# A change to a kernel

A Trainium2 kernel in raw Bass. Each change is traced through the code before it is run; then its result is given, and at the end why.

## The inputs

From the reference program:

~~~python
D_MODEL = 1024
BATCH = 1
SEQ = 256
DEPTH = 2
HEAD_DIM = 64
N_HEADS_DIFF = 4
N_HEADS_FOX = 4
N_HEADS_SB = 4
N_HEADS_DSA = 4
N_IDX_HEADS = 8
IDX_DIM = 64
TOPK_MAX = 256
ROPE_THETA = 500000.0
ROPE_DIM = HEAD_DIM // 4
Q_BLOCK = 128
D_FF = 2816
N_BRANCH = 4
NORM_EPS = 1e-6
SUBLN_EPS = 1e-5
W_DIFF = N_HEADS_DIFF * 2 * HEAD_DIM
W_FOX = N_HEADS_FOX * HEAD_DIM
W_SB = N_HEADS_SB * HEAD_DIM
W_DSA = N_HEADS_DSA * HEAD_DIM
IN_SPLITS = (
    W_DIFF, W_DIFF, W_DIFF,
    W_FOX, W_FOX, W_FOX, N_HEADS_FOX,
    W_SB, W_SB, W_SB,
    W_DSA, W_DSA, W_DSA, N_IDX_HEADS * IDX_DIM, IDX_DIM, N_IDX_HEADS,
)
IN_WIDTH = sum(IN_SPLITS)
DEPTH_2 = 1
CTX_LEN = 256
GRID_W = 64
H_A = 4
DK_A = 128
DV_A = 128
C_A = H_A * DV_A
SHORT_CONV = 5
CHUNK = 64
H_B = 8
N_B = 64
C_B = H_B * N_B
LORA_W = 64
LORA_A = 64
LORA_G = 128
A_COLS = 4 * C_A + 4 * H_A
B_COLS = 3 * C_B + 2 * LORA_W + 2 * LORA_A + LORA_G
IN_COLS = A_COLS + B_COLS + 2 * D_MODEL
N_GROUPS = 4
TOP_K = 2
def setup_inputs(seed=0):
    out = dict(first_inputs(seed))
    for name, value in second_inputs(seed + 1).items():
        if name != "x":
            out[name + "_2"] = value
    return out
def setup_inputs(seed=0):
    import zlib
    import numpy as np
    out = dict(_drawn_inputs(seed))
    spreads = {}
    factors = {'ffn1_norm': 3.379,
     'mix_norm': 2.924,
     'lam_q2': 7.79,
     'lam_k2': 3.192,
     'diff_gain': 5.582,
     'b_gate': 8.0,
     'ffn2_norm': 4.225,
     'ada_b_2': 5.162,
     'norm_mix_g_2': 3.646,
     'gdn_a_log_2': 3.123,
     'gdn_onorm_g_2': 7.61,
     'rwkv_w2_2': 6.528,
     'rwkv_a0_2': 8.0,
     'rwkv_k_k_2': 35.024,
     'rwkv_k_a_2': 4.048,
     'rwkv_lnx_g_2': 64.0,
     'rwkv_lnx_b_2': 64.0,
     'router_grp_b_2': 200.0,
     'router_exp_b_2': 56.832,
     'c_ctx_2': 4.399,
     'norm_ffn_g_2': 8.0,
     'router_grp_2': 4.484,
     'router_exp_2': 4.494,
     'moe_w_gate_2': 4.345,
     'moe_w_up_2': 4.003,
     'moe_w_down_2': 4.021}
    for name, (base, spread) in spreads.items():
        noise = np.random.default_rng([zlib.crc32(name.encode()), seed]).standard_normal(out[name].shape)
        drawn = base * np.exp(spread * noise) if base else spread * noise
        out[name] = __import__('jax').numpy.asarray(drawn.astype(out[name].dtype))
    for name, factor in factors.items():
        out[name] = (out[name] * factor).astype(out[name].dtype)
    return out
~~~

## The kernel

This version passes the check below. Parts that the changes do not touch are left out, as marked.

~~~python
import math
from contextlib import ExitStack
import numpy as np
import concourse.bass as bass
from concourse import mybir
F32 = mybir.dt.float32
F32R = mybir.dt.float32r
I32 = mybir.dt.int32
ALU = mybir.AluOpType
ACT = mybir.ActivationFunctionType
AXX = mybir.AxisListType.X
T = 256
# ... lines 13 to 21 left out
C_CAUS, C_SBM = 768, 1152
# ... lines 23 to 70 left out
class Counts:
# ... lines 72 to 79 left out
    def did(self, name, *key, by=1):
        count = SHARED.get(name, name)
        self.n[count] = self.n.get(count, 0) + by
        self.value[(name, *key)] = self.n[count]
        return self.sem(name), by
    def at(self, name, *key):
        return self.sem(name), self.known[(name, *key)] if self.known else 1
# ... lines 87 to 91 left out
    def wait_ge(self, sem, value):
        if self.seen.get(id(sem), 0) < value:
            self.engine.wait_ge(sem, value)
            self.seen[id(sem)] = value
NL = 2
NSLOT = 3
SEG = dict(aq=0, ak=512, av=1024, bq=1536, bk=1792, bv=2048, bf=2304, cq=2308, ck=2564, cv=2820,
           dq=3076, dk=3332, dv=3588, diq=3844, diq2=4132, dik=4356, diw=4420)
GROUPS = [(0, 512), (512, 1024), (1024, 1536), (1536, 2048), (2048, 2308), (2308, 2820),
          (2820, 3332), (3332, 3844), (3844, 4132), (4132, 4428)]
V_SEGS = [("av", 512, 0), ("bv", 256, 512), ("cv", 256, 768), ("dv", 256, 1024)]
K_SEGS = [("aq", 512, 0), ("ak", 512, 512), ("bq", 256, 1024), ("bk", 256, 1280), ("bf", 4, 1536),
          ("cq", 256, 1540), ("ck", 256, 1796), ("dq", 256, 2052), ("dk", 256, 2308),
          ("diq", 512, 2564), ("dik", 64, 3076), ("diw", 8, 3140)]
NK = 3148
AT = {n: a for n, _, a in V_SEGS + K_SEGS}
AT["diq2"] = AT["diq"] + 288
ISV = {n for n, _, _ in V_SEGS}
TILES = dict(aq=0, ak=4, bq=8, bk=10, cq=12, ck=14, dq=16, dk=18, diq=20, dik=24)
R_CV, R_MU, R_A0, R_KK, R_KA, R_RK, R_NM, R_NF, R_FG = (128 + r for r in (0, 60, 75, 83, 87, 91, 95, 103, 111))
ROWS2 = [("gdn_conv_2", 60), ("rwkv_mu_2", 15), ("rwkv_a0_2", 8), ("rwkv_k_k_2", 4), ("rwkv_k_a_2", 4),
         ("rwkv_r_k_2", 4), ("norm_mix_g_2", 8), ("norm_ffn_g_2", 8), ("final_norm_g_2", 8)]
R_AB, R_C, R_CC = 256, 304, 312
ROWS3 = [("ada_b_2", 48), ("c_2", 8), ("c_ctx_2", 8)]
A_Z, A_AB, B_0, G_0 = 1536, 2048, 2064, 3984
R_F1, R_MX, R_F2, R_FN, R_BG, R_DG = 0, 16, 32, 48, 56, 120
ROWS1 = [("ffn1_norm", 16), ("mix_norm", 16), ("ffn2_norm", 16), ("final_norm", 8), ("b_gate", 64),
         ("diff_gain", 2)]
BASE = 16512
SCRATCH = 1024
O_SPARE = (SCRATCH - 16384) // 4
O_CST, O_RB, O_XT, O_H, O_VEC, O_SM = 0, 3912, 16200, 18248, 22344, 22728
STAGE = 24024
X_HIGH, X_LOW, W_HIGH, W_LOW = (STAGE + x for x in (12800, 14848, 16896, 23040))
def attention_order():
    order, count = [], {"gate": 0, "third": 0, "run": 0}
    last = dict(a=3, b=3, c=3, d=3, score=16, normalise=2)
    def gates(n):
        for _ in range(n):
            for what, most in (("gate", 32), ("third", KD)):
                if count[what] < most:
                    order.append((what, count[what], 0))
                    count[what] += 1
                    break
    def run(units, most, per, beside):
        live, todo = [], list(units)
        beside = [[beside, 0, 0]]
        while live or todo or beside:
            if todo and len(live) + len(todo[0]) <= most:
                live += [[*unit, 0] for unit in todo.pop(0)]
            for lane in (live, beside):
                for u in list(lane):
                    order.append(tuple(u))
                    u[2] += 1
                    if u[2] > last[u[0]]:
                        lane.remove(u)
            count["run"] += 1
            gates(per[count["run"] % len(per)])
    def pairs(kind):
        return [[(kind, h), (kind, h + 1)] for h in (0, 2)]
    run(pairs("c") + [[("a", h)] for h in range(4)] + pairs("b"), 4, (1, 1, 2), "score")
    done = count["run"] + 1
    run(pairs("d"), 4, (0,) * done + (2, 2, 2, 2, 2, 3, 1, 2), "normalise")
    gates(32 + KD)
    return order
def attention_buffers(order):
    e, p, ne, np_, held, turned = {}, {}, 0, 0, [None] * 8, [None] * 8
    def take(table, ring, n, key, free):
        table[key] = n % 8, ring[n % 8]
        ring[n % 8] = free
        return n + 1
# ... lines 163 to 174 stand in the diff
            np_ = take(p, turned, np_, (kind, h), ("weighed", kind, h))
    return e, p
def program(nc, A, out, known):
    stack = ExitStack()
    with stack:
        counts = Counts(nc, stack, known)
        did, at, upto = counts.did, counts.at, counts.upto
        PE, DV, AC, PO, SP = (Queue(x) for x in (nc.tensor, nc.vector, nc.scalar, nc.gpsimd, nc.sync))
        V, S, P, M = nc.vector, nc.scalar, nc.gpsimd, nc.tensor
        def sb(name, col, shape, dt=F32):
            return nc.alloc_sbuf_tensor_at(name, [128, *shape], dt, offset=BASE + 4 * col)[:]
        CST = sb("CST", O_CST, [NC])
        RB = sb("RB", O_RB, [NSLOT, 4096])
        XT = sb("XT", O_XT, [KD, T])
        H = sb("H", O_H, [2, KD * T])
        VEC = sb("VEC", O_VEC, [3, 128])
        SM = sb("SM", O_SM, [1300])
        HA = H[:, 0, :].rearrange("p (k n) -> p k n", k=KD)
        HB = H[:, 1, :].rearrange("p (k n) -> p k n", k=KD)
        RST = SM[:, 144:400]
        EPS = SM[:, 400:402]
        PS = [stack.enter_context(nc.psum_tensor(f"ps{i}", [128, 512], F32))[:] for i in range(8)]
        bank_at, bank_free, bank_of = {}, [()] * 8, {}
        every_bank = tuple(range(8))
        def bank(product, *readers, among=every_bank):
            n = bank_at.get(among, 0)
            b = among[n % len(among)]
            bank_at[among] = n + 1
            for mark in bank_free[b]:
                PE.wait_ge(*at(*mark))
            bank_free[b] = readers
            bank_of[product] = b
            return PS[b]
        def ps_of(*product):
            return PS[bank_of[product]]
        def view(tensor, col, *dims):
            n = int(np.prod(dims))
            v = tensor[:, col:col + n]
            if len(dims) == 1:
                return v
            names = "abcd"[:len(dims)]
            return v.rearrange(f"p ({' '.join(names)}) -> p {' '.join(names)}",
                               **{c: d for c, d in zip(names[1:], dims[1:])})
        def cst(col, n=128):
            return CST[:, col:col + n]
        ident, ones = cst(C_ID), cst(C_ONE)
        def vec(r):
            return VEC[:, r // 128, r % 128:r % 128 + 1]
        def vec8(r):
            return VEC[:, r // 128, r % 128:r % 128 + 8]
        def mm(o, lhsT, rhs, start, stop):
            return M.matmul(o, lhsT, rhs, start=start, stop=stop, skip_group_check=True)
        def mm3(o, w, x, start, stop):
            (wh, wl), (xh, xl) = w, x
            mm(o, wl, xh, start, False)
            mm(o, wh, xl, False, False)
            return mm(o, wh, xh, False, stop)
        def rows(x):
            return x.rearrange("(k p) n -> p k n", p=128)
        def everyone(*marks):
            for x in (PE, DV, AC, PO):
# ... lines 236 to 238 left out
        def job(key, fill, free, slot=None):
            job_no[key] = len(jobs)
# ... lines 241 to 243 left out
            jobs.append((fill, free, slot))
# ... lines 245 to 329 left out
        slots = [RB[:, i, :] for i in range(NSLOT)] + [sb(f"EX{i}", STAGE + c, [4096]) for i, c in enumerate(
            (13568, 17664, 21760, 9472, 4736))] + [sb("EX5", O_H, [4096]), sb("EX6", O_SPARE, [4096])]
# ... lines 332 to 334 left out
        def slot_of(*key):
            return slots[jobs[job_no[key]][2]]
        def landed(*key):
            return at(f"ring{jobs[job_no[key]][2]}", job_no[key])
        sent, holder, in_halves = [0], {}, [0, 0]
        def load_halves(first, last):
            for half in range(2):
                for j in range(first, last):
# ... lines 343 to 346 left out
                    for i, (dst, src) in enumerate(parts):
                        nc.sync.dma_start(dst, src).then_inc(*did(f"ring{slot}", j, len(parts) * half + i, by=16))
                    if half:
                        did(f"ring{slot}", j, by=0)
            sent[0] = last
        def load_ring(upto_job):
            while sent[0] < upto_job:
# ... lines 354 to 357 left out
                fill, free, slot = jobs[j]
# ... lines 359 to 365 left out
                for i, (dst, src) in enumerate(parts):
                    if i and one_by_one_from <= j < one_by_one_to:
                        SP.wait_ge(*at(f"ring{slot}", j, i - 1))
                    nc.sync.dma_start(dst, src).then_inc(*did(f"ring{slot}", j, i, by=16))
                did(f"ring{slot}", j, by=0)
                sent[0] += 1
        class Stream:
# ... lines 373 to 379 left out
            def high(self, upto_half):
                while self.high_at < min(upto_half, len(self.halves)):
                    h = self.high_at
                    mark, (key, _, _, of, _) = self.halves[h]
                    AC.wait_ge(*landed(*key))
                    if h >= self.n:
                        AC.wait_ge(*at(*self.halves[h - self.n][1][4]))
                    S.activation(self.pair(h)[0], of(slot_of(*key)), ACT.Copy).then_inc(*did("high", *mark))
                    self.high_at += 1
            def low(self, upto_half):
                while self.low_at < min(upto_half, len(self.halves)):
                    h = self.low_at
                    mark, (key, _, _, of, _) = self.halves[h]
                    hi, lo = self.pair(h)
                    DV.wait_ge(*at("high", *mark))
                    V.tensor_tensor(lo, of(slot_of(*key)), hi.bitcast(F32), ALU.subtract).then_inc(*did("low", *mark))
# ... lines 396 to 410 left out
        def stream(name):
            return Stream(sb("wh" + name, W_HIGH, [3, 2048], F32R), sb("wl" + name, W_LOW, [3, 2048], F32R))
        XN = sb("XN", STAGE, [2, DM])
        LATER = H[:, 1, 1024:2048]
        VR = [sb("VR", STAGE + 2048, [128]), LATER[:, 0:128], LATER[:, 128:256]]
# ... lines 416 to 435 left out
        n_rows = [sum(n for _, n in table) for table in ROWS]
# ... lines 437 to 491 left out
            V.tensor_copy(VEC[:, 0, 0:n_rows[0]], ps_of("turned", "vec", 0)[:, 0:n_rows[0]]).then_inc(*did("vec", 0))
# ... lines 493 to 512 left out
                V.tensor_copy(VEC[:, v, 0:n_rows[v]], ps_of("turned", "vec", v)[:, 0:n_rows[v]]).then_inc(
                    *did("vec", v))
# ... lines 515 to 573 left out
        class Head:
            def __init__(self, st, g, source, *free):
                self.st, self.g, self.source, self.free = st, g, source, free
                self.xh, self.xl = sb("xh" + st, X_HIGH, [KD, T], F32R), sb("xl" + st, X_LOW, [KD, T], F32R)
            def act(self, k0, n):
                for mark in self.free:
# ... lines 580 to 616 left out
        def ffn(f, ws, head, then):
            st, xh, xl = f"f{f}", head.xh, head.xl
            hh, hl = sb(f"hh{f}", STAGE, [NFF, T], F32R), sb(f"hl{f}", STAGE + 5632, [NFF, T], F32R)
            sil = H[:, 0, :].rearrange("p (q s n) -> p q s n", q=4, s=2)
            S32 = sb(f"S32{f}", STAGE + 11264, [KD, 32])
            MR = sb(f"MR{f}", STAGE + 11520, [512])
# ... lines 623 to 678 left out
                    V.tensor_tensor(MOD[:, 4 * before:4 * before + 4, :], ps_of("turned", "ada", before)[:, 0:8].rearrange(
                        "p (c s) -> p c s", s=2), VEC[:, 2, 4 * before:4 * before + 4].unsqueeze(2).broadcast_to([128, 4, 2]),
                        ALU.add).then_inc(*did("mod", before))
# ... lines 682 to 767 left out
        def mixer(l, ws, head, behind, then):
            kept = sb(f"kept{l}", STAGE, [13312])
# ... lines 770 to 785 left out
        class GateWeights:
            def __init__(self, l):
                self.l = l
                self.xh, self.xl = (sb(f"gx{n}{l}", O_H + c, [KD, T], F32R) for n, c in (("h", 2048), ("l", 0)))
                self.wh = [sb(f"gw{i}{l}", c, [KD, 128], F32R) for i, c in enumerate(
                    [O_SPARE + 1024 * i for i in range(3)] + [STAGE + 27136, STAGE + 28160])]
                self.low_slots = sb(f"gwl{l}", O_RB, [NSLOT, 4096], F32R)
# ... lines 793 to 819 left out
        def project(l, PQK, VN, TMP, forget, ws, head, gw):
            SPB, FX, FA, FE, _ = forget
# ... lines 822 to 871 left out
                        S.activation(FA, FX, ACT.Abs).then_inc(*did("a"))
                        AC.wait_ge(*upto("a"))
                        S.activation(FE, FA, ACT.Exp, scale=-1.0).then_inc(*did("a"))
                        AC.wait_ge(*upto("a"))
                        S.activation(FE, FE, ACT.Ln, bias=1.0).then_inc(*did("f_log", l))
            def vector():
                ws.low(3)
                root_dve(st, RST)
                ws.low(5)
                DV.wait_ge(*at("rstd", st))
                DV.wait_ge(*at("turned", "rstd", l))
                for t in range(2):
                    ins = V.tensor_copy(by_row[:, t:t + 1], ps_of("turned", "rstd", l)[:, 128 * t:128 * t + 1])
                ins.then_inc(*did("by_row", l))
                DV.wait_ge(*at("by_row", l))
                for gi in range(len(GROUPS)):
                    ws.low(min(2 * gi + 5, 2 * len(GROUPS)))
                    DV.wait_ge(*at("proj", l, gi, 1))
                    for s, lo, hi in evictor(gi, 0)[1]:
                        ins = V.tensor_scalar(out_of(s, lo, hi, 0), ps_of("proj", l, gi, 1, 0)[:, lo - GROUPS[gi][0]:hi - GROUPS[gi][0]],
                                              by_row[:, 0:1], None, ALU.mult)
                    ins.then_inc(*did("seg_v", l, gi))
                    if gi == 4:
                        DV.wait_ge(*at("seg_v", l, gi))
                        DV.wait_ge(*at("seg_a", l, gi))
                        f = PQK[:, :, AT["bf"]:AT["bf"] + 4]
                        V.tensor_tensor(FX, f, BF[:, 4 * l:4 * l + 4].unsqueeze(1).broadcast_to([128, 2, 4]),
                                        ALU.add).then_inc(*did("f_in", l))
                    if gi == 6:
                        DV.wait_ge(*at("f_log", l))
                        V.tensor_scalar(FX, FX, -1.0, 0.0, ALU.mult, ALU.max).then_inc(*did("v"))
                        DV.wait_ge(*upto("v"))
                        V.tensor_tensor(SPB, FX, FE, ALU.add).then_inc(*did("soft_f", l))
                    if gi == len(GROUPS) - 2:
                        for k in range(KD):
                            V.scalar_tensor_tensor(out=HA[:, k, :], in0=XT[:, k, :], scalar=vec(g + k), in1=RST,
                                                   op0=ALU.mult, op1=ALU.mult).then_inc(*did("normed", l, k))
                        gw.x_low()
                    for s, nh in turned.get(gi, ()):
                        DV.wait_ge(*at("seg_v", l, gi))
                        DV.wait_ge(*at("seg_a", l, gi))
                        rotate(AT[s], nh)
            def rotate(a, nh):
                for t in range(2):
                    x = PQK[:, t, a:a + 64 * nh].rearrange("p (h d) -> p h d", d=64)
                    c8 = COS[:, t, :].unsqueeze(1).broadcast_to([128, nh, 8])
                    s8 = SIN[:, t, :].unsqueeze(1).broadcast_to([128, nh, 8])
                    tv = [TMP[:, 512 * t + 128 * i:512 * t + 128 * i + 8 * nh].rearrange("p (h d) -> p h d", d=8)
                          for i in range(4)]
                    if "rot" in counts.n:
                        DV.wait_ge(*upto("rot"))
                    for i, (lo, tab) in enumerate(((0, c8), (8, s8), (8, c8), (0, s8))):
                        V.tensor_tensor(tv[i], x[:, :, lo:lo + 8], tab, ALU.mult).then_inc(*did("v"))
                    DV.wait_ge(*upto("v"))
                    V.tensor_tensor(x[:, :, 0:8], tv[0], tv[1], ALU.subtract)
                    V.tensor_tensor(x[:, :, 8:16], tv[2], tv[3], ALU.add).then_inc(*did("rot", l, a, t))
            tensor()
            scalar()
            vector()
        def attend(l, PQK, SG, VN, YT, ST, forget, gw):
            ar = sb(f"AT{l}", STAGE + 13312, [13824])
            QKT = view(ar, 0, 25, T)
            EB, PTB = view(ar, 6400, 8, 384), view(ar, 9472, 8, 384)
            DUP, TMP = view(ar, 12544, 2, 128), view(ar, 12800, 1024)
            SPB, _, _, _, CQ = forget
            IW = ST[:, 40:56].rearrange("p (t h) -> p t h", t=2)
            SC, WK = TMP[:, 0:384], TMP[:, 384:768]
            M8 = TMP[:, 768:784].rearrange("p (t e) -> p t e", t=2)
            SQ, R2 = QKT[:, 0:4, :], QKT[:, 4:8, :]
            GC = ST[:, 56:57]
            caus, sbm = cst(C_CAUS, 384), cst(C_SBM, 384)
            BLOCKS = tuple(enumerate(((0, 128), (128, 384))))
            order = attention_order()
            e_at, p_at = attention_buffers(order)
            scored = "abd"
            stat = {key: i for i, key in enumerate([("a", h, u) for h in range(4) for u in range(2)]
                                                   + [(k, h, 0) for k in "bd" for h in range(4)])}
            src_of = []
            for s, n, _ in K_SEGS:
                if s in TILES and s != "dik":
                    for c in range(n // 128):
                        src_of.append((TILES[s] + c, AT[s] + 128 * c, s in ("aq", "bq", "cq", "dq")))
            src_of.sort()
            order_of = list(range(8, 16, 2)) + list(range(0, 8, 2)) + list(range(16, 24, 2))
            def head(s, h):
                return QKT[64 * (h % 2):64 * (h % 2) + 64, TILES[s] + h // 2, :]
            def E(*key):
                return EB[:, e_at[key][0], :]
            def PT(*key):
                return PTB[:, p_at[key][0], :]
            def before_e(queue, *key):
                if e_at[key][1]:
                    queue.wait_ge(*at(e_at[key][1][0], l, *e_at[key][1][1:]))
            def before_p(queue, *key):
                if p_at[key][1]:
                    queue.wait_ge(*at(p_at[key][1][0], l, *p_at[key][1][1:]))
            def stats(*key):
                j = stat[key]
                return (ST[:, 64 + 8 * j + 2 * a:66 + 8 * j + 2 * a] for a in range(4))
            def v_of(kind, h):
                if kind == "a":
                    return 128 * h, 128, slice(0, 128), YT[:, h, :]
                rw = slice(64 * (h % 2), 64 * (h % 2) + 64)
                return (dict(b=512, c=768, d=1024)[kind] + 64 * h, 64, rw,
                        YT[rw, dict(b=4, c=6, d=8)[kind] + h // 2, :])
            row_halves = slice(0, 64), slice(64, 128)
            def weighed_at(kind, h):
                return [h] if kind == "a" else [h - 1, h] if h % 2 else []
            behind = {8: [("seg_v", l, 5), ("seg_a", l, 5)], 0: [("rot", l, AT["aq"], 1)], 16: [("rot", l, AT["dq"], 1)],
                      20: [("rot", l, AT["diq"], 1)]}
            def third_pe(c):
                sv = slot_of("br_bc", l)[:, 2048:4096].rearrange("p (k n) -> p k n", k=2)
                PE.wait_ge(*landed("br_bc", l))
                PE.wait_ge(*at("y", l, "c", 3))
                ps = bank(("branch", l, 2, c), ("weighted", l, 2, c))
                for k in range(2):
                    ins = mm(ps[:, 0:T], sv[:, k, 128 * c:128 * c + 128], YT[:, 6 + k, :], k == 0, k == 1)
                ins.then_inc(*did("branch", l, 2, c))
            def third_dve(c):
                DV.wait_ge(*at("branch", l, 2, c))
                DV.wait_ge(*at("gated", l, 2))
                V.tensor_tensor(HB[:, c, :], ps_of("branch", l, 2, c)[:, 0:T], SG[:, 16 + c, :], ALU.mult).then_inc(
                    *did("weighted", l, 2, c))
            def tensor():
                for i in order_of:
                    for mark in behind.get(i, ()):
                        PE.wait_ge(*at(*mark))
                    turned_by = "qk_v" if (i // 2) % 2 else "qk_a"
                    turn(("turned", l, "qk", i), [(turned_by, l, i)],
                         [PQK[:, t, src_of[i + u][1]:src_of[i + u][1] + 128] for u in range(2) for t in range(2)])
                PE.wait_ge(*at("dup", l))
                turn(("turned", l, "ik"), [("qk_v", l, 24)], [DUP[:, t, :] for t in range(2)])
                ps = bank(("cum", l), ("cq", l))
                PE.wait_ge(*at("soft_f", l))
                mm(ps[:, 0:4], cst(C_TRI1), SPB[:, 0, :], True, True)
                mm(ps[:, 4:8], ones, SPB[:, 0, :], True, False)
                mm(ps[:, 4:8], cst(C_TRI1), SPB[:, 1, :], False, True).then_inc(*did("cum", l))
                PE.wait_ge(*at("qk_a", l, 12))
                PE.wait_ge(*at("qk_v", l, 14))
                for kind, h, phase in order:
                    if (kind, phase) == ("score", 0):
                        PE.wait_ge(*at("qk_a", l, 20))
                        PE.wait_ge(*at("qk_v", l, 24))
                        PE.wait_ge(*at("gate_x_low", l, 4))
                    if kind == "third":
                        third_pe(h)
                    elif kind == "gate":
                        hi, lo = gw.pair(h)
                        PE.wait_ge(*at("gate_low", l, h))
                        ps = bank(("gate", l, h), ("gate_in", l, h))
                        for k in range(KD):
                            ins = mm3(ps[:, 0:T], (hi[:, k, :], lo[:, k, :]), (gw.xh[:, k, :], gw.xl[:, k, :]), k == 0,
                                      k == KD - 1)
                        ins.then_inc(*did("gate", l, h))
                    elif kind == "score" and phase < 8:
                        if phase % 2 == 0:
                            both = [(QKT[own, 20 + phase // 2, :], QKT[own, 24, :], phase + p) for p, own in enumerate(row_halves)]
                            bs = [bank(("logit", l, "score", x), ("rel", l, x)) for _, _, x in both]
                            for ps, (q, k, _) in zip(bs, both):
                                mm(ps[:, 0:128], q[:, 0:128], k[:, 0:128], True, True)
                            for ps, (q, k, x) in zip(bs, both):
                                mm(ps[:, 128:384], q[:, 128:256], k, True, True).then_inc(*did("logit", l, "score", x))
# ... lines 1034 to 1040 left out
                    elif kind in scored and phase == 0:
                        two = [(h, 0), (h, 1)] if kind == "a" else [(h, 0), (h + 1, 0)] if h % 2 == 0 else []
                        fin = kind != "b"
                        bs = [bank(("logit", l, kind, x, u), ("maxed", l, kind, x, u)) for x, u in two]
# ... lines 1045 to 1047 left out
                        for ps, (q, k), (x, u) in zip(bs, qk, two):
                            ins = mm(ps[:, 128:384], q[:, 128:256], k, False, fin)
                            if fin:
                                ins.then_inc(*did("logit", l, kind, x, u))
                        for ps, (x, u) in zip(bs, two if kind == "b" else []):
# ... lines 1053 to 1055 left out
                            mm(ps[:, 256:384], col[1], cst(C_TRI1), False, True).then_inc(*did("logit", l, kind, x, u))
                    elif kind in scored and phase == 2:
                        ps = bank(("turned", l, kind, h), ("probs", l, kind, h))
                        PE.wait_ge(*at("mixed", l, kind, h))
                        for x in (0, 128, 256):
                            ins = M.transpose(ps[:, x:x + 128], E(kind, h, 0)[:, x:x + 128], ident)
                        ins.then_inc(*did("turned", l, kind, h))
                    elif kind == "c" and phase == 0:
                        two = [h, h + 1] if h % 2 == 0 else []
                        bs = [bank(("logit", l, "c", x), ("sticks", l, x)) for x in two]
                        for ps, x in zip(bs, two):
                            mm(ps[:, 0:256], head("ck", x)[:, 0:128], head("cq", x), True, True)
                        for ps, x in zip(bs, two):
                            mm(ps[:, 256:384], head("ck", x)[:, 128:256], head("cq", x)[:, 128:256], True, True).then_inc(
                                *did("logit", l, "c", x))
                    elif kind == "c" and phase == 2:
                        X = E("c", h, 1)
# ... lines 1073 to 1077 left out
                    elif kind in "abcd" and phase == 3:
                        two = weighed_at(kind, h)
                        bs = [bank(("weighed", l, kind, x), ("y", l, kind, x)) for x in two]
                        for ps, x in zip(bs, two):
                            col, ne, rw, _ = v_of(kind, x)
                            PE.wait_ge(*(at("stuck", l, x) if kind == "c" else at("probs", l, kind, x)))
                            mm(ps[rw, 0:256], VN[:, 0, col:col + ne], PT(kind, x)[:, 0:256], True, False)
                        for ps, x in zip(bs, two):
                            col, ne, rw, _ = v_of(kind, x)
                            mm(ps[rw, 128:256], VN[:, 1, col:col + ne], PT(kind, x)[:, 256:384], False, True).then_inc(
                                *did("weighed", l, kind, x))
            def scalar():
# ... lines 1090 to 1097 left out
                for kind, h, phase in order:
# ... lines 1099 to 1103 left out
                    elif kind == "score" and phase < 8:
                        before_e(AC, "score", phase)
                        AC.wait_ge(*at("logit", l, "score", phase))
                        S.activation(E("score", phase), ps_of("logit", l, "score", phase)[:, 0:384],
                                     ACT.Relu).then_inc(*did("rel", l, phase))
                    elif kind == "normalise" and phase == 0:
                        for h4 in range(4):
                            AC.wait_ge(*at("y", l, "a", h4))
                            S.activation(SQ[:, h4, :], YT[:, h4, :], ACT.Square).then_inc(*did("y_sq", l, h4))
                    elif kind == "normalise" and phase == 2:
                        for p in range(2):
                            root_act(f"y{l}{p}", 512, 1.0 / 128, EPS[:, 1:2],
                                     R2[:, 2 * p:2 * p + 2, :].rearrange("p a n -> p (a n)"))
                    elif kind in scored and phase == 1:
                        for u in range(2 if kind == "a" else 1):
                            mx, nm, sm, rc = stats(kind, h, u)
                            AC.wait_ge(*at("less_max", l, kind, h, u))
                            for qb, (x, y) in BLOCKS:
                                ins = S.activation(E(kind, h, u)[:, x:y], E(kind, h, u)[:, x:y], ACT.Exp,
                                                   bias=nm[:, qb:qb + 1], accum_out=sm[:, qb:qb + 1])
                            ins.then_inc(*did("exped", l, kind, h, u))
                    elif kind in scored and phase == 2:
                        before_p(AC, kind, h)
                        AC.wait_ge(*at("turned", l, kind, h))
                        S.activation(PT(kind, h), ps_of("turned", l, kind, h)[:, 0:384], ACT.Copy).then_inc(
                            *did("probs", l, kind, h))
                    elif kind == "c" and phase == 1:
                        two = [h, h + 1] if h % 2 == 0 else []
                        for x in two:
                            AC.wait_ge(*at("sticks", l, x))
                            S.activation(E("c", x, 1), E("c", x, 0), ACT.Abs).then_inc(*did("a", l, x))
                        for x in two:
                            AC.wait_ge(*at("a", l, x))
                            S.activation(E("c", x, 1), E("c", x, 1), ACT.Exp, scale=-1.0).then_inc(*did("a", l, x, "exp"))
                        for x in two:
                            AC.wait_ge(*at("a", l, x, "exp"))
                            S.activation(E("c", x, 1), E("c", x, 1), ACT.Ln, bias=1.0).then_inc(*did("log_z", l, x))
                    elif kind == "c" and phase == 2:
                        before_p(AC, "c", h)
                        AC.wait_ge(*at("stuck_in", l, h))
                        S.activation(PT("c", h), E("c", h, 0), ACT.Exp).then_inc(*did("stuck", l, h))
            def vector():
                DV.wait_ge(*at("rot", l, AT["diq"], 1))
                DV.wait_ge(*at("seg_a", l, 9))
                for i in range(2):
                    ins = V.tensor_copy(DUP[:, :, 64 * i:64 * i + 64], PQK[:, :, AT["dik"]:AT["dik"] + 64])
                ins.then_inc(*did("dup", l))
                V.tensor_copy(IW, PQK[:, :, AT["diw"]:AT["diw"] + 8]).then_inc(*did("iw", l))
                for i in order_of:
                    if (i // 2) % 2:
                        DV.wait_ge(*at("turned", l, "qk", i))
                        V.tensor_scalar(QKT[:, i:i + 2, :].rearrange("p a n -> p (a n)"), ps_of("turned", l, "qk", i),
                                        0.125 if src_of[i][2] else 1.0, None, ALU.mult).then_inc(*did("qk_v", l, i))
                DV.wait_ge(*at("turned", l, "ik"))
                V.tensor_copy(QKT[:, 24, :], ps_of("turned", l, "ik")[:, 0:256]).then_inc(*did("qk_v", l, 24))
                DV.wait_ge(*at("cum", l))
                V.tensor_scalar(ST[:, 32:40], ps_of("cum", l)[:, 0:8], -1.0, None, ALU.mult).then_inc(*did("cq", l))
                gw.low(0, 3)
                DV.wait_ge(*at("cq", l))
                for kind, h, phase in order:
                    if kind == "third":
                        third_dve(h)
                    elif kind == "gate":
                        gw.low(h + 3, h + 4)
                        if h in (28, 30):
                            y_root((h - 28) // 2)
                        if h == 30:
# ... lines 1171 to 1185 stand in the diff
                            *did("soft_z", l, h))
                    elif kind == "c" and phase == 2:
                        Z = E("c", h, 0)
                        DV.wait_ge(*at("after", l, h))
                        V.tensor_tensor(Z, Z, ps_of("after", l, h)[:, 0:384], ALU.add).then_inc(*did("stuck_in", l, h))
                    elif kind in "abcd" and phase == 3:
                        for x in weighed_at(kind, h):
# ... lines 1193 to 1199 stand in the diff
                for u in range(nu):
                    mx, nm, sm, rc = stats(kind, h, u)
                    before_e(DV, kind, h, u)
                    DV.wait_ge(*at("logit", l, kind, h, u))
                    ps = ps_of("logit", l, kind, h, u)
                    for qb, (x, y) in BLOCKS:
                        ins = V.tensor_tensor_reduce(E(kind, h, u)[:, x:y], ps[:, x:y], mask[:, x:y], 1.0, GONE, ALU.add,
                                                     ALU.max, mx[:, qb:qb + 1])
                    ins.then_inc(*did("maxed", l, kind, h, u))
                    DV.wait_ge(*at("maxed", l, kind, h, u))
                    if cq is None:
                        V.tensor_scalar(nm, mx, -1.0, None, ALU.mult).then_inc(*did("less_max", l, kind, h, u))
                    else:
# ... lines 1213 to 1218 stand in the diff
                    V.reciprocal(rc, sm).then_inc(*did("v"))
                DV.wait_ge(*upto("v"))
                rc = [list(stats(kind, h, u))[3] for u in range(nu)]
                E0 = E(kind, h, 0)
                if kind == "a":
                    V.tensor_scalar(rc[1], rc[1], NLAM[:, l:l + 1], None, ALU.mult)
                for qb, (x, y) in BLOCKS:
                    ins = V.tensor_scalar(E0[:, x:y], E0[:, x:y], rc[0][:, qb:qb + 1], None, ALU.mult)
                ins.then_inc(*(did("v") if kind == "a" else did("mixed", l, kind, h)))
                if kind == "a":
                    DV.wait_ge(*upto("v"))
                    for qb, (x, y) in BLOCKS:
                        ins = V.scalar_tensor_tensor(out=E0[:, x:y], in0=E("a", h, 1)[:, x:y], scalar=rc[1][:, qb:qb + 1],
                                                     in1=E0[:, x:y], op0=ALU.mult, op1=ALU.add)
                    ins.then_inc(*did("mixed", l, kind, h))
            def score(phase):
                if phase < 8:
                    DV.wait_ge(*at("rel", l, phase))
                    if phase:
                        DV.wait_ge(*at("scored", l, phase - 1))
                    for qb, (x, y) in BLOCKS:
                        e_ = E("score", phase)[:, x:y]
                        if phase == 0:
                            ins = V.tensor_scalar(SC[:, x:y], e_, IW[:, qb, 0:1], None, ALU.mult)
                        else:
                            ins = V.scalar_tensor_tensor(out=SC[:, x:y], in0=e_, scalar=IW[:, qb, phase:phase + 1],
                                                         in1=SC[:, x:y], op0=ALU.mult, op1=ALU.add)
                    ins.then_inc(*did("scored", l, phase))
                    return
                if phase == 8:
                    DV.wait_ge(*at("scored", l, 7))
                    V.tensor_tensor(WK, SC, caus, ALU.add).then_inc(*did("v"))
                if phase < 16:
                    DV.wait_ge(*upto("v"))
                    for qb, (x, y) in BLOCKS:
                        V.max(M8[:, qb, :], WK[:, x:y]).then_inc(*did("v"))
                    DV.wait_ge(*upto("v"))
                    for qb, (x, y) in BLOCKS:
                        V.match_replace(out=WK[:, x:y], in_to_replace=M8[:, qb, :], in_values=WK[:, x:y],
                                        imm_value=GONE).then_inc(*did("v"))
                    return
                DV.wait_ge(*upto("v"))
                V.tensor_scalar(WK, WK, -2.0e38, NEG, ALU.is_gt, ALU.mult).then_inc(*did("v"))
                DV.wait_ge(*upto("v"))
                V.tensor_tensor(SC, WK, caus, ALU.add).then_inc(*did("v"))
                DV.wait_ge(*upto("v"))
            def y_root(p):
                root_dve(f"y{l}{p}", R2[:, 2 * p:2 * p + 2, :].rearrange("p a n -> p (a n)"))
            def normalise():
                V.tensor_scalar(GC, vec(R_DG + l), 1.0 - (0.8 - 0.6 * math.exp(-0.3 * l)), None, ALU.mult).then_inc(
                    *did("v"))
                DV.wait_ge(*upto("v"))
                DV.wait_ge(*at("rstd", f"y{l}1"))
                for h in range(4):
                    V.scalar_tensor_tensor(out=YT[:, h, :], in0=YT[:, h, :], scalar=GC, in1=R2[:, h, :],
                                           op0=ALU.mult, op1=ALU.mult).then_inc(*did("y_normed", l, h))
            tensor()
            scalar()
            vector()
        BEHIND = ((1, 4, 2), (3, 8, 2), (0, 0, 4))
        def split_branches(l, weights):
# ... lines 1280 to 1284 left out
        def branches(l, SG, YT, ws, then):
            st = f"b{l}"
            yh, yl = sb(f"mbyh{l}", STAGE + 13312, [4, T], F32R), sb(f"mbyl{l}", STAGE + 8192, [4, T], F32R)
            mh, ml = sb(f"mbmh{l}", STAGE + 2048, [KD, T], F32R), sb(f"mbml{l}", STAGE + 4096, [KD, T], F32R)
# ... lines 1289 to 1406 left out
        def block2(head):
            ar = sb("AR2", STAGE, [29056])
# ... lines 1409 to 1413 left out
        class LastHead:
            def __init__(self):
                self.xs, self.xg = sb("x_sq", X_HIGH, [KD, T]), sb("xg_sq", X_LOW, [KD, T])
# ... lines 1417 to 1631 left out
        def gdn(area):
# ... lines 1633 to 1839 left out
            for n in range(8):
# ... lines 1841 to 1854 left out
                u.E, u.D = (area(W1 + 13312 + 256 * (2 * o + x), 4, 64) for x in range(2))
# ... lines 1856 to 1939 left out
            def wide_dve(u):
# ... lines 1941 to 1956 left out
                V.tensor_scalar(u.E, u.D, 0.0, None, ALU.max).then_inc(*did("d_in", u.n, "e"))
# ... lines 1958 to 1961 left out
            def wide_act(u):
                AC.wait_ge(*at("d_in", u.n, "e"))
                S.activation(u.E, u.E, ACT.Exp, scale=-1.0).then_inc(*did("exp_d", u.n))
# ... lines 1965 to 1970 left out
            def form_pool(u):
# ... lines 1972 to 1975 left out
                e4 = u.E.rearrange("p (e c) n -> p e c n", e=2)
                P.tensor_tensor(e4, e4, strict, ALU.mult).then_inc(*did("gdn_pool"))
                PO.wait_ge(*upto("gdn_pool"))
                P.tensor_tensor(u.E, u.E, G64[:, 1, u.n].unsqueeze(2).broadcast_to([128, 4, 64]), ALU.mult).then_inc(
# ... lines 1980 to 1985 left out
            def form_dve(u):
# ... lines 1987 to 1994 left out
                V.scalar_tensor_tensor(out=u.A, in0=ps[:, 0:256].rearrange("p (c n) -> p c n", c=4), scalar=-1.0, in1=u.E,
# ... lines 1996 to 2253 left out
        def rwkv(area, tail_pe, tail_act, tail_dve):
# ... lines 2255 to 2441 left out
            for i in range(8):
# ... lines 2443 to 2460 left out
                u.free = ("rw_out", i, 1) if u.lat else ("rw_state", i, 1)
# ... lines 2462 to 2636 left out
            def scan_act():
                for what, i, x in (piece for together in order for piece in together):
# ... lines 2639 to 2678 left out
                    elif what == "prep" and x == 2:
                        if i:
                            AC.wait_ge(*at("kt", i - 1))
                        if i > 2:
                            AC.wait_ge(*at(*units[i - 3].free))
# ... lines 2684 to 2715 left out
            def scan_dve():
                for what, i, x in (piece for together in order for piece in together):
                    u = units[i]
                    if what == "prep" and x == 3:
# ... lines 2720 to 2723 left out
                        if i > 2:
                            DV.wait_ge(*at(*units[i - 3].free))
# ... lines 2726 to 2995 left out
        class Route:
            def __init__(self):
                ar = sb("AR3", STAGE, [4736])
# ... lines 2999 to 3203 left out
        def gathered(route):
            ar = sb("AR4", STAGE + 25856, [3200])
# ... lines 3206 to 3360 left out
                    V.tensor_copy(HT[n % 2].rearrange("p a n -> p (a n)"), ps_of("turned", "h", n)[:, 0:T]).then_inc(
                        *did("h_out", n))
# ... lines 3363 to 3393 left out
        def dense(route):
            ar = sb("AR5", STAGE + 25856, [3200])
# ... lines 3396 to 3459 left out
                V.tensor_copy(cbT[0:32, :], ps_of("turned", "cmb")[0:32, 0:T]).then_inc(*did("cb_t"))
# ... lines 3461 to 3526 left out
                    V.tensor_scalar(self.YO[:, 1, 128 * c:128 * c + 512], ps_of("turned", st, 1, c), self.rs[:, 1:2], None,
                                    ALU.mult).then_inc(*did("out_v", st, 1, c))
# ... lines 3529 to 3601 left out
~~~

## The check

Each version is built for the chip and then run in the instruction-level simulator with its race detector on. The run must end, and the outputs must be finite and agree with the reference within bounds. A version can fail by a data race, a semaphore race, a deadlock, NaN or inf, wrong values, a read of memory that it has not written, or a refusal by the build. The simulator fills memory that was never written with NaN and refuses most reads of bytes that still belong to an earlier tile.

## Change 1, to the kernel above

~~~diff
--- before.py
+++ after.py
@@ -163,12 +163,12 @@
     for kind, h, phase in order:
         if kind == "score" and phase < 8:
             ne = take(e, held, ne, ("score", phase), ("scored", phase))
-        if kind == "a" and phase == 1:
+        if kind == "a" and phase == 0:
             ne = take(e, held, ne, ("a", h, 0), ("turned", "a", h))
             ne = take(e, held, ne, ("a", h, 1), ("mixed", "a", h))
-        if kind in "bd" and phase == 1:
+        if kind in "bd" and phase == 0:
             ne = take(e, held, ne, (kind, h, 0), ("turned", kind, h))
-        if kind == "c" and phase == 1:
+        if kind == "c" and phase == 0:
             ne = take(e, held, ne, ("c", h, 0), ("stuck", h))
             ne = take(e, held, ne, ("c", h, 1), ("after", h))
         if (kind in "abd" and phase == 2) or (kind == "c" and phase == 2):
@@ -1171,15 +1171,17 @@
                             normalise()
                     elif kind == "score":
                         score(phase)
+                    elif kind in scored and phase == 0:
+                        maximum(kind, h)
                     elif kind in scored and phase == 1:
                         soften(kind, h)
+                    elif kind == "c" and phase == 0:
+                        before_e(DV, "c", h, 0)
+                        before_e(DV, "c", h, 1)
+                        DV.wait_ge(*at("logit", l, "c", h))
+                        V.tensor_tensor(E("c", h, 0), ps_of("logit", l, "c", h)[:, 0:384], sbm, ALU.add).then_inc(
+                            *did("sticks", l, h))
                     elif kind == "c" and phase == 1:
-                        for x in (h, h + 1) if h % 2 == 0 else ():
-                            before_e(DV, "c", x, 0)
-                            before_e(DV, "c", x, 1)
-                            DV.wait_ge(*at("logit", l, "c", x))
-                            V.tensor_tensor(E("c", x, 0), ps_of("logit", l, "c", x)[:, 0:384], sbm, ALU.add).then_inc(
-                                *did("sticks", l, x))
                         Z, X = E("c", h, 0), E("c", h, 1)
                         DV.wait_ge(*at("log_z", l, h))
                         V.scalar_tensor_tensor(out=X, in0=Z, scalar=0.0, in1=X, op0=ALU.max, op1=ALU.add).then_inc(
@@ -1193,7 +1195,7 @@
                             _, _, rw, dst = v_of(kind, x)
                             DV.wait_ge(*at("weighed", l, kind, x))
                             V.tensor_copy(dst, ps_of("weighed", l, kind, x)[rw, 0:256]).then_inc(*did("y", l, kind, x))
-            def soften(kind, h):
+            def maximum(kind, h):
                 mask = SC if kind == "d" else caus
                 cq = CQ[:, :, h] if kind == "b" else None
                 nu = 2 if kind == "a" else 1
@@ -1213,6 +1215,8 @@
                         V.tensor_tensor(mx, mx, cq, ALU.add).then_inc(*did("v"))
                         DV.wait_ge(*upto("v"))
                         V.tensor_tensor(nm, cq, mx, ALU.subtract).then_inc(*did("less_max", l, kind, h, u))
+            def soften(kind, h):
+                nu = 2 if kind == "a" else 1
                 for u in range(nu):
                     mx, nm, sm, rc = stats(kind, h, u)
                     DV.wait_ge(*at("exped", l, kind, h, u))
~~~

### Trace

1. The diff, hunk by hunk.
 - `attention_buffers`: slots of the eight-deep `EB` ring for a, b, d and c are taken at phase 0 instead of 1. The free marks (`turned`, `mixed`, `stuck`, `after`) are unchanged. Score slots keep their place, and `p` slots are still taken at phase 2.
 - `vector()` dispatch: new `maximum(kind, h)` at phase 0 of a, b, d. `soften` stays at phase 1. For c, the `sbm` addition that produces `sticks` moves from phase 1 (both heads of a pair at the even head) to phase 0, one head each. It touches `E("c", h, 0)` and the logit bank.
 - `soften` is cut in two: `maximum` holds `maxed` and `less_max`, and `soften` begins at the wait on `exped`, with its own `nu`.

2. The order list must be expanded, since slots follow from it. `run` adds at most one todo entry per trip, with `most` = 4, and walks `live`, then `beside`.
 - Trip 1: c0 p0, c1 p0, score 0.
 - Trip 2: c0 p1, c1 p1, c2 p0, c3 p0, score 1.
 - Trip 3: c0 p2, c1 p2, c2 p1, c3 p1, score 2.
 - Trip 4: c0 p3, c1 p3, c2 p2, c3 p2, score 3.
 - Trip 5: c2 p3, c3 p3, a0 p0, score 4.
 - Trip 8: a0 p3, a1 p2, a2 p1, a3 p0, score 7.
 Gate and third entries fall between trips and take no E slot.

3. Slots after the change, from `table[key] = n % 8, ring[n % 8]`.
 - n=0: c0,0 in slot 0, which leaves `("stuck", 0)` as its free mark.
 - n=1: c0,1 in slot 1, mark `("after", 0)`.
 - n=2, 3: c1,0 and c1,1 in slots 2 and 3.
 - n=4: score 0 in slot 4, mark `("scored", 0)`.
 - n=5, 6: c2,0 and c2,1 in slots 5 and 6.
 - n=7: c3,0 in slot 7, with no earlier holder.
 - n=8: c3,1 in slot 0, whose stored mark is `("stuck", 0)`.
 So a ninth slot is asked for in trip 2, while c0 is only at phase 1.

4. Does the wait for slot 0 come before the work that frees it? In trip 2 the Vector queue reaches c3 p0 and runs `before_e(DV, "c", h, 1)` with h=3. This becomes `queue.wait_ge(*at("stuck", l, 0))`. The producer on ScalarE is `S.activation(PT("c", h), E("c", h, 0), ACT.Exp).then_inc(*did("stuck", l, h))` for c0 phase 2, behind `AC.wait_ge(*at("stuck_in", l, h))`. The increment of `stuck_in` is `V.tensor_tensor(Z, Z, ps_of("after", l, h)[:, 0:384], ALU.add).then_inc(*did("stuck_in", l, h))`, reached on the Vector queue at c0 p2, in trip 3. The Trainium skill's PSUM page states that VectorE's queue is strict FIFO, so that instruction cannot pass the waiting c3 p0. The chain closes on itself: DVE at c3 p0 needs `stuck(0)`, which needs `stuck_in(0)`, which stands later on DVE.

5. Could the wait be dropped or already met? `Queue.wait_ge` skips only when `seen` is already at the value. No printed Vector wait names `stuck` before this point; the other printed wait on it is PE's, at phase 3. `did` raises the count and records the new total, so `at` gives a total that includes this increment. Lines of `Counts` and the contents of `SHARED` are left out. If `stuck` shares a semaphore with other ScalarE work, that queue is FIFO too, so its total at c0 p2 still lies above all earlier ones. In layer 0 the first `stuck` is this very one.

6. Did the old placement have the same cycle? Takes at phase 1 gave score 0 n=0, c0 n=1 and 2, c1 n=3 and 4, score 1 n=5, c2 n=6 and 7, c3 n=8 and 9. Then c3,1 had slot 1 with `("stuck", 0)` as well. Its wait ran at c2 p1 in trip 3, after c0 p2 and c1 p2 in the list. `stuck_in(0)` was therefore already issued on DVE, and ScalarE could deliver `stuck(0)`. The move by one phase puts the same wait ahead of its source.

7. Does PE or ACT get around it? `after(0)` depends on c0's `soft_z`, issued at c0 p1 before the stall, so PE can probably finish it; the body is left out. That does not help, because ScalarE still needs `stuck_in(0)` from DVE. ScalarE's c2 p1 then waits for `sticks` of c3, which is also behind the stall.

8. The c pair split otherwise: is `sticks` of h+1 present for ScalarE's phase 1, which handles `[h, h + 1]` at even h? Both heads' p0 entries precede the even head's p1, and the wait `AC.wait_ge(*at("sticks", l, x))` covers each. `log_z` waits still order X. No race appears there.

9. `maximum` for a, b, d: it writes `E(kind, h, u)`, `mx` and `nm`; ScalarE waits on `less_max` before the exponential, and `soften` waits on `exped`. `stats` has a separate column set per key, so interleaved units do not overwrite each other. For b, the sum and the difference keep `DV.wait_ge(*upto("v"))` between them. The d mask `SC` is finished by score phase 16, in the first `run`. The d units belong to the second `run`, and `score` ends with `DV.wait_ge(*upto("v"))`. These close.

10. The logit banks name `maxed` and `sticks` as readers, now reached a phase earlier. That only frees banks sooner, except that DVE never gets past c3 p0. The new operands are those of the old instructions, merely moved, so engine and memory legality is unchanged; no allocation grows.

11. Ranking. The one fault found is certain on every schedule: in layer 0, second trip, the Vector queue waits for `stuck(0)` while the instruction that leads to it stands behind that wait. It precedes any output, and the wait prevents an early overwrite of slot 0, so no race or stale value comes first. The forecast is a deadlock at c3 phase 0.

Verdict before the run: it deadlocks (chance of passing: 2 in 100).

### Result

The version deadlocked.

~~~text
DeadlockException: Deadlock detected!
simulate(): machine quiescent with 22 timeline(s) still parked — deadlock:
  core 0 I-176: parked on SemWait { wait: SyncWait { sync_type: semaphore, id: 107, ant_name: Some("s_gate"), wait_mode: sem_ge_imm, wait_value: Some(8), wait_reg: None }, receive_overhead_ns: 0 }
  core 0 I-3845: parked on SemWait { wait: SyncWait { sync_type: semaphore, id: 158, ant_name: Some("s_sticks"), wait_mode: sem_ge_imm, wait_value: Some(4), wait_reg: None }, receive_overhead_ns: 12 }
  core 0 I-4845: parked on SemWait { wait: SyncWait { sync_type: semaphore, id: 165, ant_name: Some("s_stuck_in"), wait_mode: sem_ge_imm, wait_value: Some(1), wait_reg: None }, receive_overhead_ns: 8 }
  core 0 I-5104: parked on SemWait { wait: SyncWait { sync_type: semaphore, id: 163, ant_name: Some("s_stuck"), wait_mode: sem_ge_imm, wait_value: Some(1), wait_reg: None }, receive_overhead_ns: 11 }
[cut]
~~~

## Trying a fix

Step 4 found this fault: `s_stuck` at 1 is the Vector queue at c3 phase 0, `s_stuck_in` at 1 is ScalarE at c0 phase 2. `s_sticks` at 4 needs c3's addition. The early take of `("c", h, 1)` is at fault; ScalarE first writes it, at phase 1.

~~~diff
--- before.py
+++ after.py
@@ -171,4 +171,5 @@
         if kind == "c" and phase == 0:
             ne = take(e, held, ne, ("c", h, 0), ("stuck", h))
+        if kind == "c" and phase == 1:
             ne = take(e, held, ne, ("c", h, 1), ("after", h))
         if (kind in "abd" and phase == 2) or (kind == "c" and phase == 2):
@@ -1131,4 +1132,5 @@
                         two = [h, h + 1] if h % 2 == 0 else []
                         for x in two:
+                            before_e(AC, "c", x, 1)
                             AC.wait_ge(*at("sticks", l, x))
                             S.activation(E("c", x, 1), E("c", x, 0), ACT.Abs).then_inc(*did("a", l, x))
@@ -1178,5 +1180,4 @@
                     elif kind == "c" and phase == 0:
                         before_e(DV, "c", h, 0)
-                        before_e(DV, "c", h, 1)
                         DV.wait_ge(*at("logit", l, "c", h))
                         V.tensor_tensor(E("c", h, 0), ps_of("logit", l, "c", h)[:, 0:384], sbm, ALU.add).then_inc(
~~~

Trips 1 and 2 now take exactly eight slots, n=0 to 7, so c3 phase 0 waits for nothing. c2,1 and c3,1 reuse slots 0 and 1; ScalarE waits for `stuck` 0 and 1, which it issues earlier in trip 3. Later takes also find marks earlier in the list, up to d3 at n=31. The new risk is a left-out ring or semaphore that relied on the old Vector order, which weighs modestly. Chance of passing: 85 in 100.

The patched version passed the check.

The run confirms that the cycle is gone and that the left-out lines tolerate the new Vector order; the patched version was not run on a chip. "c3 phase 0 waits for nothing" goes too far: it waits for no ring mark, but still for its `logit`. The patch cures the fault. It gives up only the early reservation of `("c", h, 1)`; `sticks` and `maximum` stay at phase 0. No hunk was tested alone.

## Why change 1 failed

The rule: on an in-order queue, a wait must not stand ahead of an instruction that its own source needs. It comes from the code's wait order plus the Trainium skill's PSUM page, which gives VectorE a strict FIFO queue. Before the change, taking both c slots at phase 1 kept the Vector wait behind the addition for c0. A chip would hang too.

The trace in hindsight. Steps 3 and 4 decided it: slot 0 returning to c3 at n=8, then the Vector wait standing ahead of its own source. Step 5 left open, through the unseen `SHARED`, whether `stuck` had its own semaphore; its name and value in the message fit the first such increment. Step 7 relied on the left-out lines of PE's c phase 2 in saying PE could probably finish c0's `after`; the instruction that raises `soft_z` is printed. The parked wait for c3's `sticks` is likely PE's, reusing a bank: if each c phase 2 takes one bank in those lines, the first bank freed by c3's `sticks` is asked for at c1 phase 3. The message does not name the engine. The patched version needs no larger ring: with `("c", h, 1)` taken at phase 1, n=8 falls in trip 3, after c0 and c1 phase 2.

To carry over. When ring slots are taken a phase earlier in a software pipeline, replay the allocation and check, at each reuse, that the free mark's source does not stand later on the same in-order queue than the wait for it, or depend on an instruction that does.
